# A change to a kernel

A Trainium2 kernel in raw Bass. Each change is traced through the code before it is run; then its result is given, and at the end why.

## The inputs

From the reference program:

~~~python
D_MODEL = 1024
BATCH = 1
SEQ = 256
DEPTH = 2
N_MEM = 256
EPS = 1e-6
MOBA_HEADS = 8
MOBA_HEAD_DIM = 64
MOBA_BLOCK = 256
MOBA_TOPK = 3
MOBA_Q_CHUNK = 64
A_WIDTH = MOBA_HEADS * MOBA_HEAD_DIM
POOL_WINDOWS = (2, 4, 8, 16)
POOL_GROUP = 128
POOL_WIDTH = POOL_GROUP * len(POOL_WINDOWS)
EV_IN = 3 * A_WIDTH + POOL_WIDTH
EV_MIX = A_WIDTH + POOL_WIDTH
SGU_GROUPS = 4
SGU_GROUP = 128
SGU_CHUNK = 128
SGU_WIDTH = SGU_GROUPS * SGU_GROUP
DN_HEADS = 4
DN_HEAD_DIM = 128
DN_WIDTH = DN_HEADS * DN_HEAD_DIM
DN_CONV = 4
DN_CHUNK = 64
OD_SPLITS = [2 * SGU_WIDTH, 2 * SGU_WIDTH + 3 * DN_WIDTH,
             2 * SGU_WIDTH + 4 * DN_WIDTH, 2 * SGU_WIDTH + 4 * DN_WIDTH + DN_HEADS]
OD_IN = 2 * SGU_WIDTH + 4 * DN_WIDTH + 2 * DN_HEADS
OD_MIX = SGU_WIDTH + DN_WIDTH
XATTN_HEADS = 4
XATTN_HEAD_DIM = D_MODEL // XATTN_HEADS
D_FF = 256 * ((8 * D_MODEL // 3 + 255) // 256)
FFN_CONV = 3
N_EVEN = (DEPTH + 1) // 2
N_ODD = DEPTH // 2
RET_HEADS = 4
RET_DK = 256
NSA_HD = 64
def setup_inputs(seed=0):
    out = dict(first_inputs(seed))
    for name, value in second_inputs(seed + 1).items():
        if name != "x":
            out[name + "_2"] = value
    return out
def setup_inputs(seed=0):
    import zlib
    import numpy as np
    out = dict(_drawn_inputs(seed))
    spreads = {}
    factors = {'mem_norm': 8.0,
     'norm_xattn': 8.0,
     'sgu_ln_g': 8.0,
     'sgu_ln_b': 8.0,
     'sgu_b': 6.03,
     'dn_norm_g': 6.533,
     'norm_mix_g_2': 5.153,
     'cmp_pos_k_2': 8.0,
     'cmp_pos_v_2': 8.0,
     'norm_ffn_g_2': 5.214,
     'norm_final_g_2': 5.466}
    for name, (base, spread) in spreads.items():
        noise = np.random.default_rng([zlib.crc32(name.encode()), seed]).standard_normal(out[name].shape)
        drawn = base * np.exp(spread * noise) if base else spread * noise
        out[name] = __import__('jax').numpy.asarray(drawn.astype(out[name].dtype))
    for name, factor in factors.items():
        out[name] = (out[name] * factor).astype(out[name].dtype)
    return out
~~~

## The kernel

This version passes the check below. Parts that the changes do not touch are left out, as marked.

~~~python
from contextlib import ExitStack
import math
import numpy as np
import concourse.bass as bass
from concourse import mybir
F32 = mybir.dt.float32
F32R = mybir.dt.float32r
ALU = mybir.AluOpType
ACT = mybir.ActivationFunctionType
AX = mybir.AxisListType
P = 128
SEQ = 256
TT = SEQ // P
D = 1024
KT = D // P
# ... lines 16 to 19 left out
X_HEADS, X_DIM = 4, 256
# ... lines 21 to 28 left out
NSA_HEADS, NSA_GROUPS, NSA_HD = 16, 2, 64
# ... lines 30 to 32 left out
CMP_SEEN = (P - CMP_LEN) // CMP_STRIDE + 1
CMP_SHIFT = P // CMP_STRIDE
CMP_TILES = [(0, n) for n in range(CMP_SEEN)] + [(1, n) for n in range(CMP_SHIFT)]
assert N_CMP == CMP_SHIFT + CMP_SEEN
RING = 2
UNIT = 4096
PIECE = 512
# ... lines 40 to 45 stand in the diff
def rows_of_vectors():
    spec = [("norm_mix", 16), ("mem_norm", 8), ("ffn_conv", 264), ("norm_xattn", 16), ("norm_ffn", 16),
            ("norm_mix_g_2", 16), ("norm_ffn_g_2", 16), ("pool_scale", 4), ("sgu_b", 4),
            ("dn_conv", 48), ("cmp_pos_k_2", 32), ("cmp_pos_v_2", 32), ("final_norm", 8)]
    at, table = 0, {}
# ... lines 51 to 66 left out
        for lo, hi, k0, q0 in ((0, 256, 0, 0), (256, 384, 128, 128)):
# ... lines 68 to 103 left out
    at, table, parts = 0, {}, []
# ... lines 105 to 115 left out
N_ROWS_PAD = -(-N_ROWS // P) * P
# ... lines 117 to 120 left out
        self.full, self.empty = full, empty
        self.used = [0] * len(full)
        self.uses = {}
    def take(self, pe, key, b):
        n = self.used[b]
        assert key not in self.uses, key
        self.uses[key] = (b, n)
        self.used[b] += 1
        if n:
            pe.wait_ge(self.empty[b], n)
    def wait_full(self, eng, key):
        b, n = self.uses[key]
        eng.wait_ge(self.full[b], n + 1)
    def wait_emptied(self, eng, key):
        b, n = self.uses[key]
        eng.wait_ge(self.empty[b], n + 1)
class Steps:
    def __init__(self, sem, names):
        self.sem, self.names, self.marked = sem, names, 0
# ... lines 140 to 143 left out
    def after(self, name, i=0):
        return self.sem, i * len(self.names) + self.names.index(name) + 1
def build(nc, I, consts, out):
    ctx = ExitStack()
    with ctx:
        def sb(name, shape, dtype=F32):
            return ctx.enter_context(nc.sbuf_tensor(name, shape, dtype))
        def sem(name):
            return ctx.enter_context(nc.semaphore(name))
        ring = sb("ring", [P, RING, UNIT])
# ... lines 154 to 156 left out
        x_hi, x_lo = x_pair[:, :, 0, :], x_pair[:, :, 1, :]
# ... lines 158 to 160 left out
        E = sb("E", [P, 6, 512])
# ... lines 162 to 169 left out
        rstd = sb("rstd", [P, 2])
# ... lines 171 to 177 left out
        nothing = sb("nothing", [P, P + PIECE], F32R)
        half = sb("half", [P, 8])
# ... lines 180 to 182 left out
        wba = sb("wba", [P, KT, 8])
        dn_row = sb("dn_row", [P, 2, 4])
        dn_g = sb("dn_g", [P, P])
        sb("line_rest", [P, 8])
# ... lines 187 to 192 stand in the diff
            v = region[:, off:off + n]
            if len(shape) == 2:
                v = v.rearrange("p (a b) -> p a b", a=shape[0])
            if len(shape) == 3:
                v = v.rearrange("p (a b c) -> p a b c", a=shape[0], b=shape[1])
            return v, off + n
# ... lines 199 to 214 left out
        i_rows, _ = at(o, N_ROWS_PAD // P, P)
# ... lines 216 to 218 left out
        i_mem, _ = at(o - TT * D, TT, D)
# ... lines 220 to 227 left out
        for _ in range(2):
# ... lines 229 to 262 left out
        y_ret, _ = at(a2, TT, D)
# ... lines 264 to 270 left out
        n_pcT, o = at(o, 4, SEQ)
        n_gate, o = at(o, TT, 48)
# ... lines 273 to 278 stand in the diff
        n_x = [E[:, 2 + j, :].rearrange("p (l c) -> p l c", l=16) for j in range(2)]
        n_hid = [E[:, j, 0:256] for j in range(2)]
        g_hi, g_lo = f_hi, f_lo
        assert a2 <= HIDDEN_AT
        o = HIDDEN_AT + 2 * FF_TILES * SEQ
        g_s = []
        for _ in range(2):
# ... lines 286 to 290 left out
        onehot = [E[:, 0, :], E[:, 1, :]]
        gain_row = xnT[:, 0:4, :].rearrange("p a b -> p (a b)")
        turned = PT[:, :].rearrange("p (a n) -> p a n", n=384)
        turned_cross = PT[:, 0:1024].rearrange("p (a n) -> p a n", n=512)
# ... lines 295 to 300 stand in the diff
        w_lo_ready = sem("w_lo_ready")
        piece_started = sem("piece_started")
# ... lines 303 to 352 left out
        units = []
# ... lines 354 to 358 left out
        def cols(lst, name, w, c0, width, by_columns=False):
            v = lambda s: ring[:, s, 0:KT * width].rearrange("p (k n) -> p k n", k=KT)
            src = w[:, c0:c0 + width].rearrange("(k p) n -> p k n", p=P)
            if by_columns:
                BY_COLUMN_HALVES.add(name)
                unit(lst, name, [(lambda s, j=j: column_half(s, j), src[:, :, j * 256:(j + 1) * 256]) for j in range(2)])
                return
            unit(lst, name, [(lambda s, a=a: v(s)[:, a:a + 4, :], src[:, a:a + 4, :]) for a in (0, 4)])
# ... lines 367 to 378 left out
        for L in range(2):
# ... lines 380 to 397 left out
        for i in range(2):
            L, w = 2 + i, I["w_in_2"][i]
            for j in range(2):
                cols(units, f"{L}qr{j}", w, Q_R + j * 512, 512, by_columns=j == 1)
            for j in range(2):
                cols(units, f"{L}kr{j}", w, K_R + j * 512, 512, by_columns=True)
            for j in range(4):
# ... lines 405 to 412 stand in the diff
                v = lambda s: ring[:, s, :].rearrange("p (k n) -> p k n", k=16)
                src = I[f"cmp_w1_{n}_2"][i].rearrange("(k p) n -> p k n", p=P)
                unit(units, f"{L}cmp_{n}", [(lambda s, a=a, v=v: v(s)[:, a:a + 8, :], src[:, a:a + 8, :]) for a in (0, 8)])
# ... lines 416 to 422 left out
            cols(units, f"{L}qn1", w, Q_N + 512, 512, by_columns=True)
            compression("v")
            cols(units, f"{L}mb0", w, M_B, 512)
            values_half = lambda s, j: ring[:, s, 2048 * j:2048 * j + 4 * VALUES].rearrange("p (k n) -> p k n", k=4)
# ... lines 427 to 432 stand in the diff
                cols(units, f"{L}out{j}", I["w_out_2"][i], j * 512, 512)
            ffn_units(units, f"{L}", I["w_ffn_in_2"][i], I["w_ffn_out_2"][i])
        first_loads = units[0][1][0]
# ... lines 436 to 445 left out
        BY_CHANNELS = {f"{L}up{j}" for L in range(4) for j in range(FF_UNITS)} | {"eq", "ek", "odq", "odk", "odv"} \
            | {f"{L}{n}{j}" for L in (2, 3) for n in ("qr", "kr", "qn") for j in range(2)} | {"2kk", "3kk"} \
# ... lines 448 to 454 stand in the diff
        SPLIT = BY_CHANNELS | BY_TOKENS | BY_ROWS
        WIDE = {f"{L}up{j}" for L in (2, 3) for j in range(1, FF_UNITS)}
        AFTER_NORM = {"eq", "odq"} | {f"{L}up0" for L in range(4)} | {"2qr0", "3qr0"}
        FIRST_ROWS = {f"{L}down0" for L in range(4)} | {f"{L}oret0" for L in (2, 3)}
# ... lines 459 to 465 left out
        for name in order:
            if name in SPLIT:
# ... lines 468 to 474 stand in the diff
            n = index[name]
            for j in halves:
                eng.wait_ge(landed[n % RING][j], landed_at[name, j])
            return n % RING
# ... lines 479 to 514 left out
        def before_norm(key):
# ... lines 516 to 518 left out
            last = {"x": "mix", "f": "xo" if L < 2 else "out"}[key[1]]
# ... lines 520 to 529 left out
        B = Banks(full, empty)
        sgu_pool = Steps(sgu, ["rstd"])
# ... lines 532 to 540 left out
        EARLY = 2
# ... lines 542 to 547 left out
        class Pair:
            def __init__(self, key, seq, ring_at, **kw):
                self.key, self.seq, self.at, self.kw = key, seq, ring_at, kw
                self.e0, self.pt0 = 2 * (ring_at % 3), 2 * (ring_at % 2)
                self.s_banks = kw.get("s_banks") or ((4, 5) if ring_at % 2 == 0 else (2, 3))
        def causal_block1():
            return [Pair(("A", m), m, m, n_exp=m, bias=(c_causal, c_causal), gates=None,
                         q=lambda par, t, m=m: e_qT[HALVES[par], m, t * P:(t + 1) * P],
                         k=lambda par, n, m=m: e_kT[HALVES[par], m, 0:n],
                         v=lambda par, j, m=m: e_v[:, j, (2 * m + par) * 64:(2 * m + par + 1) * 64],
                         half=m % 2, first=True, last=True, o_key=("AO", m // 2), o_first=m % 2 == 0, o_last=m % 2 == 1,
                         extra=None, s_banks=(6, 7) if m == 1 else None) for m in range(A_HEADS // 2)]
        def cross_heads(L):
            return [Head(("X", L, a), 4 + 4 * L + a, a, n_max=4 * L + a,
                         q=lambda t, j, a=a: x_qT[:, 2 * a + j, t * P:(t + 1) * P],
                         k=lambda j, a=a: x_kT[:, 2 * a + j, :],
                         v=lambda j, c, a=a: x_v[:, j, a * X_DIM + c * P:a * X_DIM + (c + 1) * P],
                         o_key=("XO", L, a), o_bank=1 if index[f"{L}xo0"] % 2 else 3) for a in range(X_HEADS)]
        def nsa_heads(i):
            out = []
            gates = n_gate.rearrange("p t (a g) -> p a t g", g=3)
            for m in range(NSA_HEADS // 2):
                for b, (kk, vv) in enumerate(((n_ks, n_vs), (n_kw, n_vw))):
                    g, n = m // 4, 2 * m + b
                    out.append(Pair(("N", i, n), 12 + 16 * i + n, n, n_exp=4 + 16 * i + n,
                                    bias=(bias[:, 2 * m, :], bias[:, 2 * m + 1, :]), gates=gates[:, 2 * m:2 * m + 2, :, 1 + b],
                                    q=lambda par, t, m=m: n_qT[HALVES[par], m, t * P:(t + 1) * P],
                                    k=lambda par, w, kk=kk, g=g: kk[HALVES[par], g, 0:w],
# ... lines 576 to 582 stand in the diff
        def _(pe):
            mm, tr = nc.tensor.matmul, nc.tensor.transpose
            def unit_at(name):
                return wait_landed(pe, name), 2 * (index[name] % 2)
            x_parts = (x_hi, x_lo)
# ... lines 588 to 657 left out
            def split_token_major(name, x_hi, x_lo, key=None, second_half=None, after=None, made=None):
# ... lines 659 to 662 left out
                for k in range(KT):
# ... lines 664 to 673 left out
                    for t in range(TT):
                        hi, lo = x_hi[:, k, t * P:(t + 1) * P], x_lo[:, k, t * P:(t + 1) * P]
                        acc = bank[b0 + t][:, 0:n]
# ... lines 677 to 685 left out
            def rows_projection(tag, n_units, x_hi, x_lo, tiles, ready, before_last=None):
                b0 = 2 * (index[f"{tag}0"] % 2)
                for u in range(n_units):
                    name = f"{tag}{u}"
                    ready(u)
                    for p in range(pieces(name)):
# ... lines 692 to 700 left out
                        for t in range(TT):
                            b = (b0 + 2 * n) % 4 + t
                            hi, lo = x_hi[:, kt, t * P:(t + 1) * P], x_lo[:, kt, t * P:(t + 1) * P]
# ... lines 704 to 731 left out
            def token_major(name, xT, c0=0, n=512, width=512, finish=True, banks=None, **kw):
                if name in SPLIT:
                    return split_token_major(name, *xT, **kw)
                s, b0 = unit_at(name)
                w = ring[:, s, 0:KT * width].rearrange("p (k n) -> p k n", k=KT)
                for t in range(TT):
                    b = banks[t] if banks else b0 + t
                    B.take(pe, (name, "t", t), b)
                    for k in range(KT):
                        m = mm(bank[b][:, 0:n], xT[:, k, t * P:(t + 1) * P], w[:, k, c0:c0 + n],
                               start=k == 0, stop=k == KT - 1)
                    m.then_inc(full[b], 1)
                if finish:
                    unit_done()
            def turn_memory():
                for t in range(TT):
                    pe.wait_ge(xs_ready, t + 1)
                    for q in range(2):
                        B.take(pe, ("mem", "xT", t, q), 4 + 2 * t + q)
                        for k in range(4):
# ... lines 752 to 764 stand in the diff
                kw = pair.kw
                for par in range(2):
                    B.take(pe, (pair.key, "S", par), pair.s_banks[par])
# ... lines 768 to 773 left out
            def turn(pair):
                pe.wait_ge(p_ready, pair.seq + 1)
                for par in range(2):
                    b = 6 * par
                    B.take(pe, (pair.key, "T", par), b)
                    for c in range(3):
                        m = tr(bank[b][:, c * P:(c + 1) * P], E[:, pair.e0 + par, c * P:(c + 1) * P], ident[:, :])
                    m.then_inc(full[b], 1)
            def values(pair):
                kw = pair.kw
                b, c = (7, 1)[kw["o_key"][-1] % 2], kw["half"] * SEQ
                if kw["o_first"]:
                    B.take(pe, kw["o_key"], b)
                first = kw["first"]
                if kw["extra"] is not None:
                    a = 2 * kw["extra"]
                    mm(bank[b][:, c:c + SEQ], n_vc[:, a % 4 // 2, a // 8, :], n_pcT[:, a // 4, :], start=True, stop=False)
                    first = False
# ... lines 792 to 1100 left out
            for i in range(2):
# ... lines 1102 to 1127 left out
                for a in range(RET_HEADS):
# ... lines 1129 to 1137 left out
                        m.then_inc(full[6 + t], 1)
                    if a:
# ... lines 1140 to 1146 stand in the diff
                rows_projection(f"{L}oret", 4, rt_hi, rt_lo, 16, ready)
                channel_major(f"{L}kk", x_parts)
                channel_major(f"{L}qn0", x_parts)
                def hidden_units(j):
                    if j == 0:
                        pe.wait_ge(*ND.after("x", i))
                    s, _ = unit_at(f"{L}cmp_{'kv'[j]}")
# ... lines 1154 to 1201 left out
                def early_heads():
                    B.wait_emptied(pe, (f"{L}kk", 1))
# ... lines 1204 to 1206 left out
                    for t in range(TT):
                        B.wait_emptied(pe, (f"{L}vv", "t", t))
# ... lines 1209 to 1217 left out
                token_major(f"{L}mb1", x_parts, after=early_heads)
                for t in range(TT):
# ... lines 1220 to 1226 stand in the diff
                    for k in range(4 * n, 4 * n + 4):
                        b = 4 + k % 4
                        B.take(pe, ("mixT2", L, k), b)
# ... lines 1230 to 1237 stand in the diff
        @block.sync
        def _(sp):
            sp.dma_start(ident[:, :], consts[:, CONST["ident"][0]:CONST["ident"][0] + P]).then_inc(ident_loaded, 16)
            x_src = I["x"][0].rearrange("(t p) n -> p t n", p=P)
            sp.dma_start(h[:, :, 0:512], x_src[:, :, 0:512]).then_inc(x_loads, 16)
            sp.dma_start(first_weights, first_source).then_inc(first_quarter, 16)
# ... lines 1244 to 1249 stand in the diff
                return name in BY_ROWS and pieces(name) != PIECES
            def load_table():
                for j, name in enumerate(("bucket", "bucket_rev")):
                    c = CONST[name][0]
                    sp.dma_start(onehot[j][0:BUCKETS + 1, :], consts[0:BUCKETS + 1, c:c + 512]).then_inc(table_loads, 16)
                sp.dma_start(rel[0:BUCKETS, :], I["rel_bias_2"]).then_inc(table_loads, 16)
            def load_constants():
                for dst, name in ((c_pool.rearrange("p a b c -> p (a b c)"), "pool"), (c_causal, "causal"), (c_cum, "cum"),
# ... lines 1258 to 1260 left out
                    sp.dma_start(dst, consts[:, c:c + w]).then_inc(const_loads, 16)
                c = CONST["level0"][0]
                sp.dma_start(c_level.rearrange("p a b -> p (a b)"), consts[:, c:c + 6 * P]).then_inc(const_loads, 16)
                sp.dma_start(e_poolw, I["pool_w"][0].rearrange("g c d -> c g d")).then_inc(const_loads, 16)
                sp.dma_start(wba[:, :, :], I["od_w_in"][0][:, 3072:3080].rearrange("(k p) n -> p k n", p=P)).then_inc(const_loads, 16)
                sp.dma_start(dn_row[:, 0, :], I["dn_dt_bias"].broadcast_to([P, 4])).then_inc(const_loads, 16)
                sp.dma_start(dn_row[:, 1, :], I["dn_a_log"].broadcast_to([P, 4])).then_inc(const_loads, 16)
                sp.dma_start(dn_g[:, :], I["dn_norm_g"].broadcast_to([P, P])).then_inc(const_loads, 16)
                assert CONST_LOADS == 16
            for n, (name, halves) in enumerate(units):
                if n == RING:
                    sp.dma_start(i_mem, I["mem"][0].rearrange("(t p) n -> p t n", p=P)).then_inc(mem_loads, 16)
                if n == RING + 1:
                    load_constants()
                for j, loads in enumerate(halves):
                    if n == 0 and j == 1:
                        sp.dma_start(h[:, :, 512:D], x_src[:, :, 512:D]).then_inc(x_second, 16)
# ... lines 1278 to 1284 left out
                    for dst, src in loads:
                        sp.dma_start(dst(n % RING), src).then_inc(landed[n % RING][j], 16)
            for t in range(TT):
                sp.wait_ge(h_done, t + 1)
                sp.dma_start(out[0][t * P:(t + 1) * P, 512:D], xs[:, t, 512:D]).then_inc(stored, 16)
            sp.wait_ge(stored, 64)
        @block.gpsimd
        def _(pool):
# ... lines 1293 to 1298 left out
            def reciprocal_rms(key):
                pool.wait_ge(ms_ready, RMS.index(key) + 1)
                if key == "mem":
                    tt(rstd2[:, :], ms2[:, :], half[:, 0:2], ALU.pow).then_inc(rstd_ready, 1)
                elif key == "2m":
                    tt(rstd2[:, :], ms2[:, :], half[:, 0:2], ALU.pow)
                    pool.drain()
                    tt(rstd[:, :], rstd[:, :], rstd2[:, :], ALU.mult).then_inc(rstd_ready, 1)
                else:
                    tt(rstd[:, :], ms[:, :], half[:, 0:2], ALU.pow).then_inc(rstd_ready, 1)
            def remainders(*names, first=0, end=None):
                for name in names:
                    for p in range(first, end or pieces(name)):
# ... lines 1312 to 1317 stand in the diff
            remainders("ek")
            reciprocal_rms("mem")
            remainders("ev", "ep", "0mix0", "0mix1", "0xkv0", "0xkv1", "0xkv2")
# ... lines 1321 to 1335 left out
            tt(mv[:, 0:2, 1], mv[:, 0:2, 1], half[:, 0:2], ALU.pow).then_inc(*sgu_pool.mark("rstd"))
            remainders("odg", first=HELD - 1)
            pool.wait_ge(*DV.after("A"))
# ... lines 1339 to 1355 left out
            for t in range(TT):
# ... lines 1357 to 1360 left out
                tt(small[w], small[w], half[:, 0:4], ALU.pow).then_inc(*DP.mark(f"orstd{t}"))
# ... lines 1362 to 1366 left out
            for i in range(2):
# ... lines 1368 to 1378 left out
                for r in range(8):
# ... lines 1380 to 1385 left out
                    pool.drain()
# ... lines 1387 to 1394 stand in the diff
                B.wait_emptied(pool, ("3down", t, 0))
# ... lines 1396 to 1398 left out
        def _(act):
            A = nc.scalar.activation
            def copy(o, i_, **kw):
                return A(o, i_, ACT.Copy, **kw)
            def round_weights(name, first=0, end=None):
                if name not in SPLIT:
                    return
                s = index[name] % RING
                known = set()
                for p in range(first, end or pieces(name)):
                    if name == "eq" and p < 2:
                        act.wait_ge(first_quarter, 16)
                    else:
                        fresh = [j for j in halves_of(name, p) if j not in known]
                        wait_landed(act, name, fresh)
                        known.update(fresh)
                    if first_piece[name] or p >= HELD:
                        act.wait_ge(piece_started, first_piece[name] + (p - HELD + 2))
                    src, view = piece_of(name, s, p)
                    copy(view(w_hi), src).then_inc(w_hi_ready, 1)
# ... lines 1419 to 1424 left out
            def high_x(key, ks):
                z, g = NORMS.index(key), gains(key)
                for k in ks:
                    half_key, src = turned_bank(key, k)
                    B.wait_full(act, half_key)
                    copy(x_hi[:, k, :], src, scale=g(k)).then_inc(x_hi_ready, 1)
            def high_mix(L, ks):
                for k in ks:
                    B.wait_full(act, ("mixT2", L, k))
                    copy(x_hi[:, k, :], bank[4 + k % 4][:, 0:SEQ]).then_inc(mixed_hi_ready, 1)
            def first_unit(name, key, high=high_x):
# ... lines 1436 to 1438 left out
                high(key, (2, 3))
# ... lines 1440 to 1452 stand in the diff
                    B.wait_emptied(act, (pair.key, "S", par))
                    for t, lo, hi in ((0, 0, P), (1, P, 384)):
                        m = A(E[:, r, lo:hi], E[:, r, lo:hi], ACT.Exp, bias=nmax[:, r, t:t + 1], scale=-1.0, accum_out=sums[:, r, t:t + 1])
                m.then_inc(exp_ready, 1)
            def probabilities(pair):
                for par in range(2):
                    B.wait_full(act, (pair.key, "T", par))
                    copy(turned[:, pair.pt0 + par, :], bank[6 * par][:, 0:384]).then_inc(empty[6 * par], 1)
# ... lines 1461 to 1476 left out
            def probabilities_cross(hd):
                B.wait_full(act, (hd.key, "T"))
                b = B.uses[(hd.key, "T")][0]
                copy(turned_cross[:, hd.at % 2, :], bank[b][:, :]).then_inc(empty[b], 1)
            def evacuate(key, dst, **kw):
# ... lines 1482 to 1488 left out
                A(dst, src, f, **kw).then_inc(empty[b], 1)
            def row_loads_of(name):
                r0, count = ROWS[name]
                src, done = vector_rows(I[name]), 0
# ... lines 1493 to 1523 left out
            first = CMP_SEEN * NSA_HEADS
# ... lines 1525 to 1672 left out
            def high_dmix(ks):
                for k in ks:
                    B.wait_full(act, ("dmixT", k))
                    b = B.uses[("dmixT", k)][0]
                    copy(x_hi[:, k, :], bank[b][:, 0:SEQ]).then_inc(mixed_hi_ready, 1)
# ... lines 1678 to 1697 left out
            for i in range(2):
# ... lines 1699 to 1717 left out
                        retention_high(a - 1)
                    round_weights(following, HELD - 1)
# ... lines 1720 to 1731 stand in the diff
                round_weights(f"{L}kk", 0, HELD - 1)
                for t in range(TT):
# ... lines 1734 to 1741 left out
                def hidden_copy(j):
                    B.wait_full(act, ("hid", L, j))
                    copy(n_hid[j], bank[6][:, 0:256]).then_inc(empty[6], 1)
# ... lines 1745 to 1772 left out
                for t in range(TT):
                    b = B.uses[(f"{L}vv", "t", t)][0]
                    B.wait_full(act, (f"{L}vv", "t", t))
                    for c0, dst in ((0, n_vs), (P, n_vw)):
                        copy(dst[:, t, :, :], bank[b][:, c0:c0 + P].rearrange("p (a b) -> p a b", a=2), scale=rstd[:, t:t + 1])
                    A(n_gate[:, t, :], bank[b][:, 2 * P:VALUES], ACT.Sigmoid, scale=rstd[:, t:t + 1]).then_inc(empty[b], 1)
                round_weights(f"{L}mb1", HELD - 1)
                for pair in nsa_heads(i)[:EARLY]:
                    exps(pair)
                for t in range(TT):
# ... lines 1783 to 1790 stand in the diff
                round_weights(f"{L}onsa1")
                first_unit(f"{L}out0", L, high_mix)
                round_weights(f"{L}out1")
                first_unit(f"{L}up0", f"{L}f")
                for j in range(FF_UNITS):
# ... lines 1796 to 1802 left out
                    if f"{L}up{j}" in WIDE:
                        for c in range(2):
                            b = B.uses[(f"{L}up{j}", c)][0]
                            A(g_s[j % 2][:, c, :], bank[b][:, 0:SEQ], ACT.Silu).then_inc(empty[b], 1)
                    else:
                        evacuate((f"{L}up{j}", 0), g_s[j % 2][:, 0:2, :], func=ACT.Silu)
                if i:
                    B.wait_full(act, (f"3up{FF_UNITS - 1}", 3))
                    act.dma_start(gain_row, I["norm_final_g_2"].rearrange("(o n) -> o n", o=1).broadcast_to([P, D])).then_inc(gain_loads, 16)
# ... lines 1812 to 1819 left out
            for t in range(TT):
                copy(xs[:, t, 0:512], xs[:, t, 0:512], scale=rstd[:, t:t + 1]).then_inc(out_done, 1)
# ... lines 1822 to 1825 left out
        def _(dve):
# ... lines 1827 to 1871 left out
            def evacuate_split(key, where):
                B.wait_full(dve, key)
                b = B.uses[key][0]
                hi, lo = x_hi[where], x_lo[where]
# ... lines 1876 to 1923 left out
            def heads(hs, out, made=0):
                n = len(hs)
                for step in range(made, n + 4):
                    if step < n:
                        maxima(hs[step])
                    if 0 <= step - 1 < n:
                        scale(hs[step - 1])
                    if step >= 4:
                        out(hs[step - 4])
# ... lines 1933 to 1940 left out
            def scale(pair):
# ... lines 1942 to 1982 left out
            def evacuate_scaled(key, dst, scale=1.0):
                b = B.uses[key][0]
                B.wait_full(dve, key)
                stt(dst, bank[b][:, :].rearrange("p (a b) -> p a b", a=2), scale, two(R_b[:, :]), ALU.mult, ALU.mult).then_inc(empty[b], 1)
# ... lines 1987 to 2008 left out
            for t in range(TT):
                B.wait_full(dve, ("ev", "t", t))
                b = B.uses[("ev", "t", t)][0]
                ts(e_v[:, t, :], bank[b][:, :], rstd[:, t:t + 1], None, ALU.mult).then_inc(empty[b], 1)
# ... lines 2013 to 2024 left out
            for t in range(TT):
                B.wait_full(dve, ("ep", "t", t))
                b = B.uses[("ep", "t", t)][0]
                ts(e_p[:, t, :], bank[b][:, :], rstd[:, t:t + 1], None, ALU.mult).then_inc(empty[b], 1)
            for q in range(2):
                evacuate(("pooled", q), e_pooled[:, 2 * q:2 * q + 2, :])
            def store_mixed(hd):
# ... lines 2032 to 2037 stand in the diff
                b = B.uses[("poolout", q)][0]
# ... lines 2039 to 2045 left out
                tt(x_lo[v], mixT[v], x_hi[v], ALU.subtract).then_inc(empty[b], 1)
# ... lines 2047 to 2081 left out
            def split_hidden(v, hi, lo, j):
# ... lines 2083 to 2085 left out
                tt(lo[:, 2 * j:2 * j + 2, :], v, hi[:, 2 * j:2 * j + 2, :], ALU.subtract).then_inc(ff_h, 1)
# ... lines 2087 to 2224 left out
            nc.vector.tensor_copy(small[:, 22, 0:1], small[:, 15, 0:1]).then_inc(*DV.mark("A"))
# ... lines 2226 to 2275 left out
            for c in range(4):
                t, e = c // 2, c % 2
                lo, hi = 64 * e, 64 * e + 64
# ... lines 2279 to 2313 left out
            for i in range(2):
# ... lines 2315 to 2346 left out
                def retention_low(a):
                    for t in range(TT):
# ... lines 2349 to 2351 left out
                        tt(rt_lo[where], bank[4 + t][:, :].rearrange("p (a b) -> p a b", a=4), rt_hi[where],
                           ALU.subtract).then_inc(empty[4 + t], 1)
                for a in range(RET_HEADS):
# ... lines 2355 to 2360 left out
                    for t, r, b, o in tiles:
# ... lines 2362 to 2364 left out
                        ts(o, bank[b][:, :], mv[:, r, 0:1], mv[:, r, 1:2], ALU.subtract, ALU.mult).then_inc(empty[b], 1)
# ... lines 2366 to 2371 left out
                retention_low(RET_HEADS - 1)
                B.wait_full(dve, (f"{L}oret", 1, 1))
# ... lines 2374 to 2385 stand in the diff
                for j in range(2):
                    for g in range(NSA_GROUPS):
# ... lines 2388 to 2402 left out
                B.wait_full(dve, (f"{L}kk", 1))
# ... lines 2404 to 2425 left out
                tt(flat, flat, spread(n_s[:, 0, :], N_CMP), ALU.subtract).then_inc(*ND.mark("cz"))
# ... lines 2427 to 2436 left out
                B.wait_emptied(dve, (f"{L}vv", "t", 1))
                tt(n_s[:, 0, :].rearrange("p (t a) -> p t a", t=2), n_s[:, 1, :].rearrange("p (t a) -> p t a", t=2),
                   n_gate.rearrange("p t (a g) -> p t a g", g=3)[:, :, :, 0], ALU.mult)
# ... lines 2440 to 2446 stand in the diff
                        tt(x_lo[:, k, :], bank[4 + k % 4][:, 0:SEQ], x_hi[:, k, :], ALU.subtract).then_inc(empty[4 + k % 4], 1)
# ... lines 2448 to 2453 stand in the diff
                        b = B.uses[(f"{L}onsa{n}", "t", t)][0]
# ... lines 2455 to 2463 left out
                for j in range(FF_UNITS):
                    if f"{L}up{j}" in WIDE:
# ... lines 2466 to 2477 left out
                        for c in range(2):
                            tt(g_lo[:, 2 * j + c, :], products[c][:, 0:SEQ], g_hi[:, 2 * j + c, :],
                               ALU.subtract).then_inc(empty[B.uses[(f"{L}up{j}", 2 + c)][0]], 1)
# ... lines 2481 to 2494 left out
                    tt(g_lo[:, 2 * j:2 * j + 2, :], v, g_hi[:, 2 * j:2 * j + 2, :], ALU.subtract).then_inc(empty[b], 1)
# ... lines 2496 to 2525 left out
~~~

## The check

Each version is built for the chip and then run in the instruction-level simulator with its race detector on. The run must end, and the outputs must be finite and agree with the reference within bounds. A version can fail by a data race, a semaphore race, a deadlock, NaN or inf, wrong values, a read of memory that it has not written, or a refusal by the build. The simulator fills memory that was never written with NaN and refuses most reads of bytes that still belong to an earlier tile.

## Change 1, to the kernel above

~~~diff
--- before.py
+++ after.py
@@ -40,6 +40,8 @@
 PIECES = UNIT // PIECE
 REGION = 23300
 HIDDEN_AT = 8384
+PARTS_AT = 17152
+FILL_STEPS, FILL_BANK = 16, 3
 HELD = 4
 VALUES = 304
 Q_R, K_R, V_R, G_R, Q_N, KV_N, GATE_N, M_A, M_B = 0, 1024, 2048, 4096, 6144, 7168, 7936, 7984, 9008
@@ -187,6 +189,11 @@
         with ExitStack() as below:
             below.enter_context(nc.sbuf_tensor("below_hidden", [P, HIDDEN_AT], F32))
             hidden = below.enter_context(nc.sbuf_tensor("hidden", [P, 2, FF_TILES, SEQ], F32R))
+        with ExitStack() as below:
+            below.enter_context(nc.sbuf_tensor("below_heads_parts", [P, PARTS_AT], F32))
+            heads_pair = below.enter_context(nc.sbuf_tensor("heads_pair", [P, KT, 2, SEQ], F32R))
+            fill_w = below.enter_context(nc.sbuf_tensor("fill_w", [P, 2, 2, SEQ], F32R))
+        o_hi, o_lo = heads_pair[:, :, 0, :], heads_pair[:, :, 1, :]
         region = sb("region", [P, REGION])
         def at(off, *shape):
             n = int(np.prod(shape))
@@ -273,6 +280,8 @@
         n_w2, o = at(o, 2, 2, NSA_HD)
         n_hT, o = at(o, 2, 2, 32)
         n_s, o = at(o, 2, 2 * NSA_HEADS)
+        assert o <= PARTS_AT, o
+        n_ma, o = at(PARTS_AT + KT * 2 * SEQ + 4 * SEQ, TT, 512)
         assert o <= REGION, o
         parts = hidden[:, :, :, :].rearrange("p a b c -> p (a b c)")[:, 0:32 * SEQ].rearrange("p (k n) -> p k n", n=SEQ)
         rt_lo, rt_hi = parts[:, 0:16, :], parts[:, 16:32, :]
@@ -295,6 +304,9 @@
         bank = [ctx.enter_context(nc.psum_tensor(f"bank{b}", [P, 512], F32)) for b in range(8)]
         full = [sem(f"bank_full{b}") for b in range(8)]
         empty = [sem(f"bank_empty{b}") for b in range(8)]
+        fill_ready = sem("fill_ready")
+        fill_started = sem("fill_started")
+        heads_hi = sem("heads_hi")
         landed = [[sem(f"half{j}_landed{s}") for j in range(2)] for s in range(RING)]
         unit_read = sem("unit_read")
         w_hi_ready = sem("w_hi_ready")
@@ -405,8 +417,7 @@
                 cols(units, f"{L}vr{j}", w, V_R + j * 512, 512)
             for j in range(4):
                 cols(units, f"{L}gr{j}", w, G_R + j * 512, 512)
-            for j in range(2):
-                cols(units, f"{L}ma{j}", w, M_A + j * 512, 512)
+            cols(units, f"{L}ma0", w, M_A, 512)
             for j in range(4):
                 rows(units, f"{L}oret{j}", I["w_o_ret_2"][i], j * 512, 4)
             def compression(n):
@@ -427,6 +438,7 @@
             unit(units, f"{L}vv", [[(lambda s, j=j, c0=c0, n=n, f=values_half: f(s, j)[:, :, c0:c0 + n], columns(c, n)[:, 4 * j:4 * j + 4, :])
                                     for c0, c, n in ((0, KV_N + 384, P), (P, KV_N + 640, 176))] for j in range(2)])
             cols(units, f"{L}mb1", w, M_B + 512, 512)
+            cols(units, f"{L}ma1", w, M_A + 512, 512)
             for j in range(2):
                 cols(units, f"{L}onsa{j}", I["w_o_nsa_2"][i], j * 512, 512)
             for j in range(2):
@@ -448,7 +460,8 @@
             | {f"{L}{n}{j}" for L in (0, 1) for n in ("xq", "xkv") for j in range(2)}
         BY_TOKENS = {"ev", "ep", "ozu", "ozv", "odg"} | {f"{L}{n}{j}" for L in (0, 1) for n in ("mix", "xo") for j in range(2)} \
             | {f"{L}xkv{j}" for L in (0, 1) for j in (2, 3)} | {f"{L}{n}{j}" for L in (2, 3) for n in ("vr", "gr") for j in range(4)} \
-            | {f"{L}{n}{j}" for L in (2, 3) for n in ("ma", "mb", "onsa", "out") for j in range(2)}
+            | {f"{L}{n}{j}" for L in (2, 3) for n in ("mb", "onsa", "out") for j in range(2)} | {"2ma0", "3ma0"}
+        FILL = {"2ma1": 0, "3ma1": 1}
         BY_ROWS = {f"{L}down{j}" for L in range(4) for j in range(DOWN_UNITS)} | {f"{L}oret{j}" for L in (2, 3) for j in range(4)}
         NARROW = {"2vv", "3vv"}
         BY_TOKENS |= NARROW
@@ -468,7 +481,7 @@
                 assert n_pieces % HELD == 0
                 first_piece[name] = n_pieces
                 n_pieces += pieces(name)
-            else:
+            elif name not in FILL:
                 whole_number[name] = n_whole
                 n_whole += 1
         def wait_landed(eng, name, halves=(0, 1)):
@@ -576,7 +589,8 @@
                                     v=lambda par, j, vv=vv, g=g: vv[:, j, g, :],
                                     half=m % 2, first=b == 0, last=b == 1, o_key=("NO", i, m // 2),
                                     o_first=m % 2 == 0 and b == 0, o_last=m % 2 == 1 and b == 1, extra=m if b == 0 else None))
-            out[1].s_banks = (6, 7)
+            for n, pair in enumerate(out):
+                pair.s_banks = ((4, 5), (6, 7))[n] if n < EARLY else tuple((4, 5, 2)[(2 * n + par) % 3] for par in range(2))
             return out
         block = ctx.enter_context(nc.Block())
         @block.tensor
@@ -752,13 +766,17 @@
                             m = tr(bank[4 + 2 * t + q][:, k * P:(k + 1) * P], xs[:, t, (4 * q + k) * P:(4 * q + k + 1) * P],
                                    ident[:, :])
                         m.then_inc(full[4 + 2 * t + q], 1)
-            def heads(hs, first=0):
+            def heads(hs, first=0, between=None):
                 n = len(hs)
                 for step in range(first, n + 3):
                     if step < n:
                         scores(hs[step])
+                    if between:
+                        between(step, 0)
                     if 0 <= step - 2 < n:
                         turn(hs[step - 2])
+                    if between:
+                        between(step, 1)
                     if step >= 3:
                         values(hs[step - 3])
             def scores(pair):
@@ -1140,7 +1158,6 @@
                         turn_retention(a - 1)
                 token_major(f"{L}ma0", x_parts)
                 turn_retention(RET_HEADS - 1)
-                token_major(f"{L}ma1", x_parts)
                 def ready(u):
                     for t in range(TT):
                         B.wait_emptied(pe, ("rT", L, u, t))
@@ -1220,7 +1237,28 @@
                     B.wait_emptied(pe, ("pcT", L, t))
                 for t in range(TT):
                     B.wait_emptied(pe, (f"{L}vv", "t", t))
-                heads(nsa_heads(i), first=EARLY)
+                def fill(step, t):
+                    q = step - EARLY - (step > EARLY + KT)
+                    if q >= FILL_STEPS or step == EARLY + KT:
+                        return
+                    n, k = q // KT, q % KT
+                    if t == 0:
+                        if k == 0:
+                            B.take(pe, ("fill", L, n), FILL_BANK)
+                        pe.wait_ge(fill_ready, i * FILL_STEPS + q + 1)
+                    w = fill_w[:, q % 2]
+                    acc = bank[FILL_BANK][:, t * SEQ:(t + 1) * SEQ]
+                    hi, lo = x_hi[:, k, t * P:(t + 1) * P], x_lo[:, k, t * P:(t + 1) * P]
+                    start = k == 0 and t == 0
+                    mm(acc, hi, w[:, 0, :], start=start, stop=False)
+                    mm(acc, lo, w[:, 0, :], start=False, stop=False)
+                    m = mm(acc, hi, w[:, 1, :], start=False, stop=k == KT - 1 and t == 1)
+                    if t == 1:
+                        if k == KT - 1:
+                            m.then_inc(full[FILL_BANK], 1)
+                        else:
+                            m.then_inc(fill_started, 1)
+                heads(nsa_heads(i), first=EARLY, between=fill)
                 def turn_mix(n):
                     for t in range(TT):
                         B.wait_emptied(pe, (f"{L}onsa{n}", "t", t))
@@ -1230,8 +1268,8 @@
                         for t in range(TT):
                             m = tr(bank[b][:, t * P:(t + 1) * P], xs[:, t, k * P:(k + 1) * P], ident[:, :])
                         m.then_inc(full[b], 1)
-                token_major(f"{L}onsa0", x_parts, made=lambda k: ("NO", i, k // 2))
-                token_major(f"{L}onsa1", x_parts, after=lambda: turn_mix(0))
+                token_major(f"{L}onsa0", (o_hi, o_lo), made=lambda k: ("NO", i, k // 2))
+                token_major(f"{L}onsa1", (o_hi, o_lo), after=lambda: turn_mix(0))
                 token_major(f"{L}out0", x_parts, second_half=lambda: turn_mix(1), made=lambda k: ("mixT2", L, k))
                 token_major(f"{L}out1", x_parts, after=lambda: turn_h(ffn_key, 0))
                 ffn(L, g_hi, g_lo)
@@ -1244,6 +1282,8 @@
             def half_free(name, j):
                 if name in SPLIT:
                     sp.wait_ge(w_lo_ready, first_piece[name] + last_piece_of(name, j) + 1)
+                elif name in FILL:
+                    sp.wait_ge(fill_ready, (FILL[name] + 1) * FILL_STEPS)
                 else:
                     sp.wait_ge(unit_read, whole_number[name] + 1)
             def short(name):
@@ -1312,6 +1352,21 @@
                         pool.wait_ge(w_hi_ready, first_piece[name] + (p + 1))
                         src, view = piece_of(name, index[name] % RING, p)
                         tt(view(w_lo), src, view(w_hi), ALU.subtract).then_inc(w_lo_ready, 1)
+            def fill_weights(name):
+                s, i = wait_landed(pool, name), FILL[name]
+                src = ring[:, s, :].rearrange("p (k n) -> p k n", k=KT)
+                for q in range(FILL_STEPS):
+                    n, k = q // KT, q % KT
+                    if q >= 2:
+                        used = q - 1
+                        if used % KT == 0:
+                            B.wait_full(pool, ("fill", i + 2, used // KT - 1))
+                        else:
+                            pool.wait_ge(fill_started, i * (FILL_STEPS - 2) + used - used // KT)
+                    w, v = fill_w[:, q % 2], src[:, k, n * SEQ:(n + 1) * SEQ]
+                    nc.gpsimd.tensor_copy(w[:, 0, :], v)
+                    pool.drain()
+                    tt(w[:, 1, :], v, w[:, 0, :], ALU.subtract).then_inc(fill_ready, 1)
             remainders("eq")
             reciprocal_rms("0m")
             pool.drain()
@@ -1387,8 +1442,10 @@
                     tt(mv[:, r:r + 1, 1], mv[:, r:r + 1, 1], half[:, 0:1], ALU.pow).then_inc(gn_rstd, 1)
                     if r % 2:
                         remainders(following, first=HELD)
-                remainders(f"{L}ma1", f"{L}oret0", f"{L}oret1", f"{L}oret2", f"{L}oret3", f"{L}kk")
-                remainders(f"{L}qn0", f"{L}qn1", f"{L}mb0", f"{L}vv", f"{L}mb1", f"{L}onsa0", f"{L}onsa1", f"{L}out0", f"{L}out1")
+                remainders(f"{L}oret0", f"{L}oret1", f"{L}oret2", f"{L}oret3", f"{L}kk")
+                remainders(f"{L}qn0", f"{L}qn1", f"{L}mb0", f"{L}vv", f"{L}mb1")
+                fill_weights(f"{L}ma1")
+                remainders(f"{L}onsa0", f"{L}onsa1", f"{L}out0", f"{L}out1")
                 ffn(L)
             pool.wait_ge(gain_loads, 32)
             for t in range(TT):
@@ -1440,13 +1497,15 @@
                 round_weights(name, 2, 5)
                 high(key, (4, 5, 6, 7))
                 round_weights(name, 5)
-            def heads(hs, first=0):
+            def heads(hs, first=0, between=None):
                 n = len(hs)
-                for step in range(n + 2):
+                for step in range(n + 4 if between else n + 2):
                     if first <= step - 1 < n:
                         exps(hs[step - 1])
-                    if step >= 2:
+                    if 0 <= step - 2 < n:
                         probabilities(hs[step - 2])
+                    if between:
+                        between(step)
             def exps(pair):
                 for par in range(2):
                     r = pair.e0 + par
@@ -1720,12 +1779,9 @@
                 def gate_a(j):
                     for t in range(TT):
                         evacuate((f"{L}ma{j}", "t", t), E[:, 2 * j + t, :], func=ACT.Sigmoid, scale=rstd[:, t:t + 1])
-                round_weights(f"{L}ma1", 0, HELD - 1)
+                round_weights(f"{L}oret0", 0, HELD - 1)
                 gate_a(0)
                 retention_high(RET_HEADS - 1)
-                round_weights(f"{L}ma1", HELD - 1)
-                round_weights(f"{L}oret0", 0, HELD - 1)
-                gate_a(1)
                 round_weights(f"{L}oret0", HELD - 1)
                 for j in range(1, 4):
                     round_weights(f"{L}oret{j}")
@@ -1783,8 +1839,26 @@
                     evacuate(("pcT", L, t), n_pcT[:, :, t * P:(t + 1) * P])
                 for t in range(TT):
                     evacuate((f"{L}mb1", "t", t), xs[:, t, 512:D], func=ACT.Copy, scale=rstd[:, t:t + 1])
-                heads(nsa_heads(i), first=EARLY)
+                pairs = nsa_heads(i)
+                def fill_out(n):
+                    B.wait_full(act, ("fill", L, n))
+                    for t in range(TT):
+                        m = copy(n_ma[:, t, n * SEQ:(n + 1) * SEQ], bank[FILL_BANK][:, t * SEQ:(t + 1) * SEQ], scale=rstd[:, t:t + 1])
+                    m.then_inc(empty[FILL_BANK], 1)
+                def outputs_high(step):
+                    if step == EARLY + KT:
+                        fill_out(0)
+                    if 0 <= step - 4 < len(pairs) and pairs[step - 4].kw["o_last"]:
+                        key = pairs[step - 4].kw["o_key"]
+                        q = key[-1]
+                        if q % 2 == 0:
+                            B.wait_full(act, key)
+                            copy(o_hi[:, 2 * q:2 * q + 2, :], bank[7][:, :].rearrange("p (a b) -> p a b", a=2)).then_inc(heads_hi, 1)
+                heads(pairs, first=EARLY, between=outputs_high)
+                fill_out(1)
                 round_weights(f"{L}onsa0")
+                for t in range(TT):
+                    A(n_ma[:, t, :], n_ma[:, t, :], ACT.Sigmoid)
                 for t in range(TT):
                     m = A(xs[:, t, 512:D], xs[:, t, 512:D], ACT.Sigmoid)
                 m.then_inc(*NA.mark("gate"))
@@ -2032,6 +2106,19 @@
                 if hd.kw["o_last"]:
                     q = hd.kw["o_key"][-1]
                     evacuate_split(hd.kw["o_key"], np.s_[:, 2 * q:2 * q + 2, :])
+            def store_heads(hd):
+                if not hd.kw["o_last"]:
+                    return
+                _, i, q = hd.kw["o_key"]
+                b, w = (7, 1)[q % 2], np.s_[:, 2 * q:2 * q + 2, :]
+                src = bank[b][:, :].rearrange("p (a b) -> p a b", a=2)
+                B.wait_full(dve, hd.kw["o_key"])
+                if q % 2:
+                    nc.vector.tensor_copy(o_hi[w], src)
+                    drain()
+                else:
+                    dve.wait_ge(heads_hi, 2 * i + q // 2 + 1)
+                tt(o_lo[w], src, o_hi[w], ALU.subtract).then_inc(empty[b], 1)
             heads(causal_block1(), store_mixed, made=EARLY)
             for q in range(2):
                 B.wait_full(dve, ("poolout", q))
@@ -2374,12 +2461,10 @@
                 for v in (n_vc, n_pc):
                     m = nc.vector.memset(v.rearrange("p a b c -> p (a b c)"), 0.0)
                 m.then_inc(zero_ready, 1)
-                for n in range(2):
-                    for t in range(TT):
-                        B.wait_emptied(dve, (f"{L}ma{n}", "t", t))
-                        B.wait_emptied(dve, (f"{L}oret", t, n))
-                        v = y_ret[:, t, n * 512:(n + 1) * 512]
-                        tt(v, v, E[:, 2 * n + t, :], ALU.mult)
+                for t in range(TT):
+                    B.wait_emptied(dve, (f"{L}ma0", "t", t))
+                    B.wait_emptied(dve, (f"{L}oret", t, 0))
+                    tt(y_ret[:, t, 0:512], y_ret[:, t, 0:512], E[:, t, :], ALU.mult)
                 drain()
                 B.wait_full(dve, (f"{L}kk", 0))
                 b = B.uses[(f"{L}kk", 0)][0]
@@ -2440,7 +2525,7 @@
                 drain()
                 tt(flat, flat, spread(n_s[:, 0, :], N_CMP), ALU.mult).then_inc(*ND.mark("pc"))
                 dve.wait_ge(bias_loads, BIAS_LOADS * 16)
-                heads(nsa_heads(i), store_mixed)
+                heads(nsa_heads(i), store_heads)
                 def low_mix(n):
                     for k in range(4 * n, 4 * n + 4):
                         dve.wait_ge(mixed_hi_ready, 8 + 8 * i + k + 1)
@@ -2448,6 +2533,9 @@
                 for n in range(2):
                     if n:
                         dve.wait_ge(*NA.after("gate", i))
+                        for t in range(TT):
+                            B.wait_emptied(dve, (f"{L}oret", t, 1))
+                            tt(y_ret[:, t, 512:D], y_ret[:, t, 512:D], n_ma[:, t, :], ALU.mult)
                     for t in range(TT):
                         B.wait_emptied(dve, (f"{L}mb{n}", "t", t))
                         B.wait_full(dve, (f"{L}onsa{n}", "t", t))
~~~

### Trace

1. The hunks, in diff order.
 - Constants PARTS_AT=17152, FILL_STEPS=16, FILL_BANK=3.
 - `heads_pair` [P,8,2,256] and `fill_w` [P,2,2,256], F32R, laid over `region`; views `o_hi`, `o_lo`.
 - `assert o <= PARTS_AT`; `n_ma` at 17152+4096+1024.
 - Semaphores fill_ready, fill_started, heads_hi.
 - Unit `ma1` moves from after `ma0` to after `mb1`; it leaves BY_TOKENS, enters FILL, and takes no `whole_number`.
 - Score banks per pair: (4,5), (6,7), then a rotation over 4,5,2.
 - PE: `heads` gains `between`; `fill` runs 16 quarter products in bank 3; onsa reads o_hi/o_lo.
 - SP: `half_free` for FILL. Pool: `fill_weights`.
 - ACT: `outputs_high`, `fill_out`, later sigmoid of n_ma; gate_a(1) removed.
 - DVE: `store_heads`; second half of the y_ret gate moved late.

2. Space. heads_pair takes 8*2*256=4096 words at 17152..21248; fill_w 1024 words to 22272; n_ma 1024 words to 23296. REGION is 23300, so `assert o <= REGION` holds by 4 words. The region size is unchanged, so SBUF does not grow. `assert o <= PARTS_AT` is evaluated at build; its sum is in left-out lines, though the old code required only 23300. The constant 17152 against HIDDEN_AT+32*256=16576 leaves 576 words above `parts`, which fits a deliberate choice.

3. Overlap of the new buffers with older users. `hidden` spans 8384 to 8384+2*FF_TILES*256; D_FF is 2816, so FF_TILES=22 and it ends at 19648; g_s follows. Thus heads_pair overlaps f_lo and g_s. Who used them before? Among the earlier users is the ffn of the previous layer, whose down units PE finished before h was complete and the next norm ran. Pool's first fill_w write follows its remainders for `mb1`, which depend on landed units and PE progress through that layer; the earlier ffn is long consumed. At the end, g_hi/g_lo/g_s of the same layer are written after `up0`, which follows out1, after onsa1's reads of o_hi/o_lo. n_ma at 22272..23296 could meet g_s: two buffers of unprinted size after 19648. DVE finishes n_ma before `up0`, and ACT writes g_s only after up products. Ordered.

4. Ring and order. The units become mb0, vv, mb1, ma1, onsa0. `index` moves by none overall, since one unit moved across an interval: the units between ma0 and mb1 shift by one slot. With b0=2*(index%2), bank pairs swap for oret, kk, qn, mb and vv. Every take uses `empty` counts, so the swap is tracked. A hard-coded bank would matter: `copy(n_hid[j], bank[6]...)` is outside 0..3. Code for kk reads `b = B.uses[(f"{L}kk", 0)][0]`. Lookups are dynamic in the printed lines. `rows_projection` uses index of tag0 too.

5. SP release of ma1's slot: `fill_ready >= (FILL+1)*16`. fill_ready increments after each remainder tt, the last reader of the raw weights; the drain covers the preceding copy. For ma1 loading, SP waits for the occupant two earlier, vv; fine. PE's unit_read numbering skips FILL and PE calls no unit_done there. Consistent.

6. fill_started arithmetic. PE increments on t==1 for k!=7: 7 per n, 14 per layer = FILL_STEPS-2. Pool at q wants q-1 quarters used: used=1..14. used=1 -> 1; used=7 -> 7; used=8 -> waits full for fill 0; used=9 -> 9-1=8, and by then quarter indexes 0..6 (7) and 8 (1) total 8. Correct. Layer 3 starts at q=0 with no wait, reusing fill_w from layer 2's quarters 14 and 15; the Pool did ffn and later units in between, ordered through w_hi_ready from much later PE progress.

7. `B.wait_full(pool, ("fill", i+2, 0))`: L equals i+2, and uses is filled when the PE block is traced, before pool. `full[3]` counts per use; the last matmul at k=7,t=1 increments it. In that case fill_started does not increment. Good.

8. Bank 3 accumulation: `start = k == 0 and t == 0`. The Trainium skill's PSUM page says a first_mm matmul clears bits over the whole 2 KiB bank and later non-start matmuls overwrite where bits are clear. t=1 covers columns 256..511, so its first product overwrites and later ones add. All 128 partitions are written. The interleaving of other banks does not touch bank 3: scores use 2,4,5, turns 0 and 6, values 7 and 1. Sound.

9. Step count. EARLY=2; PE steps run 2..n+2 with n=16, that is 2..18. q=step-2-(step>10). Step 2..9 gives 0..7, step 10 skipped, step 11..18 gives 8..15. All 16 quarters run in exactly 17 steps. At step 11 t=0 k=0, PE takes bank 3 and waits `empty[3]`, from fill_out(0), called by ACT at step 10.

10. Deadlock question: does ACT at step 10 depend on PE beyond step 11? ACT step 10 does exps(pair 9), probabilities(pair 8), then fill_out(0) needing PE step 9. Probabilities(8) needs turn(8), PE step 10, reached before step 11's take. Then outputs_high(10) tests pairs[6]: m=3, b=0, not o_last. o_last is at n%4==3: pairs 3,7,11,15 at ACT steps 7,11,15,19; ACT range ends at n+3=19, so included. Step 11: pair 7, q=1, odd, DVE handles. Step 7: pair 3 q=0 values at PE step 6; PE step 6 needs probabilities 3 at ACT step 5. Fine. Step 15: pair 11, values at PE step 14, needing prob 11 at ACT step 13. Fine.

11. DVE: `store_heads` for hd at step-4. At step 7, pair 3 store, DVE first does maxima(7), needing scores(7), PE step 7, then scale(6), then waits heads_hi from ACT step 7, which needs exps(6), produced by DVE scale(6) or earlier. ACT step 7 also does probabilities(5), turn(5) at PE step 7. PE step 7 turn(5) needs p_ready 5. No cycle. Does scores(7) in PE block on a bank? Rotation: pair n, par uses (2n+par)%3. Pair 7: 14%3=2 ->bank 2, 15%3=0 ->bank 4. Their prior users are pair 5 par 1 (11%3=2) and pair 6 par 0 (12%3=0). So scores(7) waits for pair 6's bank to be emptied: by DVE scale(6), presumably in `scale`, the left-out body, as ACT waits `B.wait_emptied(act, (pair.key,"S",par))` before exps. But DVE at step 7 runs maxima(7) before scale(6).

12. That needs tracing. PE: scores(7) par 0 in bank 2 takes after pair 5's emptying, done at DVE step 6. Par 1 in bank 4 takes after pair 6 par 0 is emptied; DVE empties it in scale(6), step 7, behind `maxima(hs[7])`. If maxima(7) waits for both pars before scale(6), a cycle forms: PE waits empty[4]; DVE waits full[4]. Does maxima evacuate? In the previous code pairs alternate (4,5)/(2,3), allowing two pairs in flight, which is consistent with either emptying in maxima or in scale. The body of maxima is left out.

13. Which is likelier from printed lines? exps reads `E[:, r, lo:hi]` with scale=-1.0 and nmax after `wait_emptied(S)`, so some DVE operation writes the scaled, biased scores into E, releasing S. `maxima` fills nmax; `scale(pair)` uses gates and probably sums, with `p_ready` as its output: step-1 placement and "pair.kw gates" fit normalization of exponentials after exp_ready. Since ACT does exps(step-1) and DVE scale(step-1) in step, and scale precedes turn through `p_ready`, scale needs exp_ready; it is the normalizer. Then maxima evacuates the scores into E with bias, emptying S. Also, scale after exps of the same pair rules out emptying there, because exps waits for S emptied. So pair 6's banks empty in maxima(6) at step 6 and the cycle of step 12 vanishes.

14. Bank 7 and 6: pair 1 uses (6,7), early; values q=0 takes 7 afterward. Early heads take bank 6 after the hid users are done, as before. Bank 2 is free of vv/mb1 through empty waits.

15. x_hi and x_lo: fill reads them through step 18; formerly store_mixed overwrote them. Outputs now go to o_hi, so x stays intact until mixT2, written by ACT/DVE after turn_mix on PE, behind all fills. `high_mix` waits full of mixT2, later in PE order. Good.

16. E rows: gate_a(0) writes E[0..1]; DVE multiplies before E reuse, as before; gate_a(1) rows 2..3 are unused. y_ret second half awaits oret emptied and `NA gate`. ACT's n_ma sigmoids precede the gate increment on the same FIFO queue, but they carry no increment of their own; ACT pipelining of completions follows order. The sigmoid reads n_ma written by fill_out(1), with the piece_started waits of round_weights("onsa0") between: from its fourth piece on they need PE's first onsa0 matmul, which waits for ACT's first onsa0 copy, issued after fill_out(1). The increment of the later xs sigmoid covers both. y_ret at `a2` must survive until then: it already was read in the mix at this point. y_ret after the tt is read next by the mix; there is room for a missing DVE drain, but the per-t order places t=1's multiply and a left-out drain between.

17. heads_hi: 2 per layer, 2*i+q//2+1 gives 1,2 then 3,4. ACT and DVE both read bank 7 only in order: DVE waits heads_hi. Odd q is DVE alone on bank 1. onsa0's `made` key ("NO",i,k//2) waits emptied, which covers o_hi since ACT precedes DVE.

18. Forecast: the counters, banks and overlays all close. The riskiest access is the rotation of score banks over 4,5,2, closed by the exps wait on S emptied, which places the release in maxima; the unprinted maxima body and the PARTS_AT assert leave some doubt. A pass is expected.

Verdict before the run: it passes the check (chance of passing: 69 in 100).

### Result

The version passed the check. It also gave the right result on a Trainium2 chip.

## Why change 1 passed

A near version failed with a data race:

~~~text
PsumBankConflict: PSUM bank conflict (core 0): Activation READ(bank7) and the earlier PE WRITE(bank7) both use PSUM bank 7, partitions 0-31, and nothing orders them: the earlier instruction is PE instruction #7015 and engine Activation is only synchronized with PE instructions through #7011.
Prior Instruction I-9171 :  PE Matmult out=[dt.float32@bank7_set+256:[[512, 128], [1, 256]]] in=[dt.float32@region_set+15584:[[23300, 128], [1, 256]], dt.float32@region_set+14304:[[23300, 128], [1, 128]]] start_tensor_calc=True stop_tensor_calc=False tile_size=(128, 128) tile_position=(0, 0) 
[cut]
~~~

From that version to this one (the hunks that bear on the fault; 5 others are left out):

~~~diff
--- before.py
+++ after.py
@@ -303,7 +303,6 @@
         turned_cross = PT[:, 0:1024].rearrange("p (a n) -> p a n", n=512)
         bank = [ctx.enter_context(nc.psum_tensor(f"bank{b}", [P, 512], F32)) for b in range(8)]
-        bank += [bank[7][:, e * SEQ:(e + 1) * SEQ] for e in range(2)]
-        full = [sem(f"bank_full{b}") for b in range(8)] + [sem(f"outputs_full{e}") for e in range(2)]
-        empty = [sem(f"bank_empty{b}") for b in range(8)] + [sem(f"outputs_empty{e}") for e in range(2)]
+        full = [sem(f"bank_full{b}") for b in range(8)]
+        empty = [sem(f"bank_empty{b}") for b in range(8)]
         fill_ready = sem("fill_ready")
         fill_started = sem("fill_started")
@@ -589,7 +588,8 @@
                                     k=lambda par, w, kk=kk, g=g: kk[HALVES[par], g, 0:w],
                                     v=lambda par, j, vv=vv, g=g: vv[:, j, g, :],
-                                    o_bank=8 + m % 2, half=0, first=b == 0, last=b == 1, o_key=("NO", i, m),
-                                    o_first=b == 0, o_last=b == 1, extra=m if b == 0 else None))
-            out[1].s_banks = (6, 7)
+                                    half=m % 2, first=b == 0, last=b == 1, o_key=("NO", i, m // 2),
+                                    o_first=m % 2 == 0 and b == 0, o_last=m % 2 == 1 and b == 1, extra=m if b == 0 else None))
+            for n, pair in enumerate(out):
+                pair.s_banks = ((4, 5), (6, 7))[n] if n < EARLY else tuple((4, 5, 2)[(2 * n + par) % 3] for par in range(2))
             return out
         block = ctx.enter_context(nc.Block())
@@ -800,5 +800,5 @@
             def values(pair):
                 kw = pair.kw
-                b, c = kw["o_bank"], kw["half"] * SEQ
+                b, c = (7, 1)[kw["o_key"][-1] % 2], kw["half"] * SEQ
                 if kw["o_first"]:
                     B.take(pe, kw["o_key"], b)
@@ -1844,15 +1844,15 @@
                     B.wait_full(act, ("fill", L, n))
                     for t in range(TT):
-                        m = copy(n_ma[:, t, n * SEQ:(n + 1) * SEQ], bank[1][:, t * SEQ:(t + 1) * SEQ], scale=rstd[:, t:t + 1])
-                    m.then_inc(empty[1], 1)
+                        m = copy(n_ma[:, t, n * SEQ:(n + 1) * SEQ], bank[FILL_BANK][:, t * SEQ:(t + 1) * SEQ], scale=rstd[:, t:t + 1])
+                    m.then_inc(empty[FILL_BANK], 1)
                 def outputs_high(step):
                     if step == EARLY + KT:
                         fill_out(0)
-                    done = step - 4
-                    if 0 <= done < len(pairs) and pairs[done].kw["o_last"]:
-                        key = pairs[done].kw["o_key"]
-                        if key[-1] % 2 == 0:
+                    if 0 <= step - 4 < len(pairs) and pairs[step - 4].kw["o_last"]:
+                        key = pairs[step - 4].kw["o_key"]
+                        q = key[-1]
+                        if q % 2 == 0:
                             B.wait_full(act, key)
-                            copy(o_hi[:, key[-1], :], bank[8 + key[-1] % 2][:, :]).then_inc(heads_hi, 1)
+                            copy(o_hi[:, 2 * q:2 * q + 2, :], bank[7][:, :].rearrange("p (a b) -> p a b", a=2)).then_inc(heads_hi, 1)
                 heads(pairs, first=EARLY, between=outputs_high)
                 fill_out(1)
@@ -2110,13 +2110,14 @@
                 if not hd.kw["o_last"]:
                     return
-                _, i, m_ = hd.kw["o_key"]
-                src = bank[hd.kw["o_bank"]][:, :]
+                _, i, q = hd.kw["o_key"]
+                b, w = (7, 1)[q % 2], np.s_[:, 2 * q:2 * q + 2, :]
+                src = bank[b][:, :].rearrange("p (a b) -> p a b", a=2)
                 B.wait_full(dve, hd.kw["o_key"])
-                if m_ % 2:
-                    nc.vector.tensor_copy(o_hi[:, m_, :], src)
+                if q % 2:
+                    nc.vector.tensor_copy(o_hi[w], src)
                     drain()
                 else:
-                    dve.wait_ge(heads_hi, i * KT // 2 + m_ // 2 + 1)
-                tt(o_lo[:, m_, :], src, o_hi[:, m_, :], ALU.subtract).then_inc(empty[hd.kw["o_bank"]], 1)
+                    dve.wait_ge(heads_hi, 2 * i + q // 2 + 1)
+                tt(o_lo[w], src, o_hi[w], ALU.subtract).then_inc(empty[b], 1)
             heads(causal_block1(), store_mixed, made=EARLY)
             for q in range(2):
~~~

The easiest place to break is bank 7. PE accumulates attention outputs there, while ACT copies the high part and DVE subtracts. The near version cut it into two aliases, `bank[7][:, e * SEQ:(e + 1) * SEQ]`, each with its own full and empty semaphores, and gave head pair `m` the alias `8 + m % 2`. ACT's `copy(o_hi[:, key[-1], :], bank[8 + key[-1] % 2][:, :])` waited only for its own half. PE could be writing the other half: the message shows a PE write at `bank7_set+256`, with ACT synchronized only through #7011 while the write is #7015. The part of the message shown does not name the ACT instruction; it is likely that copy.

The deciding rule, in the message and in the Trainium skill's PSUM page, is that two engines must be ordered by bank and quadrant; disjoint columns do not help.

Here one key covers both head pairs and the whole bank: `o_key=("NO", i, m // 2)`, with `(7, 1)[kw["o_key"][-1] % 2]` choosing the bank. `B.wait_full(act, key)` waits for the finished group. PE's next group in bank 7 passes `B.take`, which waits for the `empty[b]` increment on DVE's subtraction, itself behind `dve.wait_ge(heads_hi, 2 * i + q // 2 + 1)`. So ACT's read precedes that write.

The trace in hindsight. On the outputs in bank 7 the trace has step 17, which ordered ACT and DVE by heads_hi. It did not state that the same chain, through `empty[b]` and `B.take`, keeps PE's next write behind ACT's read; step 18 ranked the score-bank rotation as riskiest instead.

Step 11 is false in "exps(6), produced by DVE scale(6) or earlier": ACT itself runs `exps(hs[step - 1])`.

Steps 12 and 13 rest on the left-out bodies of `maxima` and `scale`, and step 16 on "a left-out drain". The result settles that no deadlock arose from the 4, 5, 2 rotation, that `assert o <= PARTS_AT` held, and that the unprinted ordering around y_ret sufficed in the run; it does not show which function empties the score banks.

To carry over. When a change alters how attention outputs share a PSUM bank, check that every reader on another engine is ordered against PE writes to the whole bank, including its other columns, and that the release waits for all readers.
